# A change to a kernel

A Trainium2 kernel in raw Bass. Each change is traced through the code before it is run; then its result is given, and at the end why.

## The inputs

From the reference program:

~~~python
D_MODEL = 1024
BATCH = 1
SEQ = 256
DEPTH = 2
N_META = 16
CHUNK = 128
PAD = CHUNK
ROPE_THETA = 10000.0
EPS = 1e-6
LB_FLOOR = 1e-30
RET_HEADS = 4
RET_DK = 128
RET_DV = 256
HG_HEADS = 8
HG_DK = 128
HG_DV = 128
DA_HEADS = 8
DA_DH = 64
DA_DV = 2 * DA_DH
N_BRANCH = 3
BRANCH_WIDTH = 1024
D_FF = 2816
CONV_W = 3
Q_BLOCK = 128
MASK_VALUE = -1e30
RET_QK_W = RET_HEADS * RET_DK
RET_V_W = RET_HEADS * RET_DV
HG_K_W = HG_HEADS * HG_DK
HG_V_W = HG_HEADS * HG_DV
DA_QK_W = DA_HEADS * 2 * DA_DH
DA_V_W = DA_HEADS * DA_DV
IN_SPLITS = (RET_QK_W, RET_QK_W, RET_V_W, RET_V_W, HG_K_W, HG_K_W, HG_V_W, HG_V_W, DA_QK_W, DA_QK_W, DA_V_W, N_BRANCH * D_MODEL)
IN_WIDTH = sum(IN_SPLITS)
F32 = jnp.float32
MLA_HEADS = 4
MLA_Q_RANK = 256
MLA_KV_RANK = 128
MLA_NOPE = 64
MLA_ROPE = 32
MLA_V = 64
CONV_WIDTH = 256
CONV_K = 3
DSA_HEADS = 4
DSA_HEAD_DIM = 64
IDX_HEADS = 8
IDX_DIM = 32
DSA_TOPK_MAX = 256
GLA_HEADS = 4
GLA_DK = 32
GLA_DV = 64
GLA_GATE_RANK = 16
GLA_TAU = 16.0
def setup_inputs(seed=0):
    out = dict(first_inputs(seed))
    for name, value in second_inputs(seed + 1).items():
        if name != "x":
            out[name + "_2"] = value
    return out
def setup_inputs(seed=0):
    import zlib
    import numpy as np
    out = dict(_drawn_inputs(seed))
    spreads = {}
    factors = {'mla_q_norm_g_2': 6.956, 'mla_kv_norm_g_2': 3.991, 'gla_b_gate_2': 2.868}
    for name, (base, spread) in spreads.items():
        noise = np.random.default_rng([zlib.crc32(name.encode()), seed]).standard_normal(out[name].shape)
        drawn = base * np.exp(spread * noise) if base else spread * noise
        out[name] = __import__('jax').numpy.asarray(drawn.astype(out[name].dtype))
    for name, factor in factors.items():
        out[name] = (out[name] * factor).astype(out[name].dtype)
    return out
~~~

## The kernel

This version passes the check below. Parts that the changes do not touch are left out, as marked.

~~~python
from contextlib import ExitStack
import concourse.bass as bass
import numpy as np
from concourse import mybir
F32 = mybir.dt.float32
F32R = mybir.dt.float32r
I32 = mybir.dt.int32
ALU = mybir.AluOpType
ACT = mybir.ActivationFunctionType
AXX = mybir.AxisListType.X
P = 128
DEPTH = 2
D_MODEL = 1024
KT = D_MODEL // P
N_META = 16
SEQ = 256
T1 = N_META + SEQ
T2 = SEQ
# ... lines 19 to 24 left out
SLAB = 8
RING = 4
RET_HEADS, HG_HEADS, DA_HEADS = 4, 8, 8
# ... lines 28 to 34 left out
TILES_HG = [("hq", h) for h in range(8)] + [("hf", h) for h in range(8)] + [("hi", h) for h in range(8)] \
# ... lines 36 to 43 left out
TILES_RG = [("rg", h) for h in range(8)]
# ... lines 45 to 47 left out
SLABS1 = -(-BLOCKS1 // (SLAB * RING)) * RING
BLOCKS2 = 207 + 4 * KT * (KT + 2) + KT * KT + 2 * FT * KT + FT * KT
# ... lines 50 to 61 stand in the diff
                  ("lbf", KT)]:
    PAR1[_name] = (_at, _n)
    _at += _n
NPAR1, NPAR1_IN = _at, PAR1["nlam"][0]
PAR2 = {}
_at = 0
for _name, _n in [("gatt", KT), ("gffn", KT), ("gq", 2), ("gkv", 1), ("cw", 6), ("bg", 1), ("ggla", 1)]:
    PAR2[_name] = (_at, _n)
    _at += _n
NPAR2 = _at
# ... lines 72 to 78 stand in the diff
        at, n = CONST[name]
        c[:a.shape[0], at:at + n] = a.reshape(a.shape[0], n)
# ... lines 81 to 108 left out
    put("restart", np.tile((np.arange(T1) % P != 0).astype(np.float32), (P, 1)))
# ... lines 110 to 115 left out
class Signal:
    def __init__(self, sem, known):
        self.sem, self.known, self.count = sem, known, 0
    def done(self, key=0, by=1):
        self.count += by
        self.known[key] = self.count
        return self.sem, by
    def upto(self, key=0):
        return self.sem, self.known.get(key, 1)
# ... lines 125 to 143 left out
def program(nc, x_meta, w1, par1, lb, lam, final1, w2, par2, positions, final2, consts, out, known):
    with ExitStack() as ctx:
        def sb(name, n, dt=F32):
            return ctx.enter_context(nc.sbuf_tensor(name, [P, n], dt))
        def sem(name):
            return ctx.enter_context(nc.semaphore(name))
        psum = ctx.enter_context(nc.psum_tensor("psum", [P, 8, 512], F32))
        x_sb = sb("x_sb", KT * T1)
# ... lines 152 to 156 left out
        ring = sb("ring", RING * SLAB * P)
        ring_hi = sb("ring_hi", RING * SLAB * P, F32R)
        ring_lo = sb("ring_lo", RING * SLAB * P, F32R)
        cst = sb("cst", NCONST)
        par1_sb = sb("par1_sb", DEPTH * NPAR1)
        cur = sb("cur", NPAR1)
        par2_sb = sb("par2_sb", DEPTH * NPAR2)
        fin_sb = sb("fin_sb", 2 * KT)
        small = sb("small", 96)
        tab_sb = sb("tab_sb", 2 * T2)
        pos_sb = sb("pos_sb", T2, I32)
# ... lines 168 to 186 left out
        X1 = x_sb[:, :].rearrange("p (k t) -> p k t", t=T1)
        H1, L1, Q1 = [t[:, :].rearrange("p (k t) -> p k t", t=T1) for t in (hn_hi, hn_lo, hn_sq)]
        H2, L2, Q2 = [t[:, 0:KT * T2].rearrange("p (k t) -> p k t", t=T2) for t in (hn_hi, hn_lo, hn_sq)]
        OUT2 = x_sb[:, 0:KT * T2].rearrange("p (k t) -> p k t", t=T2)
        cosR, sinR, cosD, sinD = const("cosR"), const("sinR"), const("cosD"), const("sinD")
        rotR, rotD, rotM = const("rotR"), const("rotD"), const("rotM")
        ident, ones, ones64 = const("ident"), const("ones"), const("ones64")
        causal, restart, eps, one = const("causal"), const("restart"), const("eps"), const("one")
        retD, lvl = const("retD", T1), const("lvl", P)
# ... lines 196 to 220 left out
        RS, a = view(a, T1)
        LT, _ = view(a, 8, P)
        SQ, a = view(a, 2, T1)
        TMP, a = view(a, 2, T1)
# ... lines 225 to 236 left out
        lb_sb, b = view(0, 2 * KT)
        lb_e, b = view(b, 2 * KT)
        lb_t, b = view(b, KT)
        lam_sb, b = view(b, DEPTH * 4 * 64)
# ... lines 241 to 245 left out
        X2, a = view(0, KT, T2)
        SGM, a = view(a, 2, T2)
        TP2, a = view(a, 2, 2 * T2)
# ... lines 249 to 295 left out
        def par(name, i=0):
            at = PAR1[name][0] + i
            return cur[:, at:at + 1]
        def parb(name, i=0):
            at = PAR2[name][0] + i
            return cur[:, at:at + 1]
        STAGED = [k for k in TILES_HG + TILES_FILL if k[0] in VALUES or k[0] in ROT]
        s1_slot = {k: i % 2 for i, k in enumerate(STAGED)}
        slab_loaded = [sem(f"slab_loaded{i}") for i in range(RING)]
        slab_hi = [sem(f"slab_hi{i}") for i in range(RING)]
        slab_lo = [sem(f"slab_lo{i}") for i in range(RING)]
        slab_free = [sem(f"slab_free{i}") for i in range(RING)]
# ... lines 308 to 314 stand in the diff
        pe_in, act_in, dve_in = sem("pe_in"), sem("act_in"), sem("dve_in")
        def signals(section, names):
# ... lines 317 to 330 stand in the diff
            stream = {"n": 0, "release": None, "layer": None, "first": 0, "per": 0}
            def mm(out_, lhsT, rhs, first, last, done=None):
                i = nc.tensor.matmul(out_, lhsT=lhsT, rhs=rhs, start=first, stop=last)
                if done is not None:
                    i.then_inc(*done)
                elif stream["release"] is not None:
                    i.then_inc(slab_used[stream["release"]], 1)
                    stream["release"] = None
            def weight_block():
                n = stream["n"]
                k = n // SLAB
                if n % SLAB == 0:
                    pe.wait_ge(slab_lo[k % RING], stream["layer"] * stream["per"] + (stream["first"] + k // RING + 1))
# ... lines 344 to 349 left out
            def product(b, key, rhs, tokens, ready=None, ready_lo=None):
# ... lines 351 to 353 left out
                for i, (hi, lo) in enumerate(rhs):
# ... lines 355 to 361 left out
                    else:
                        late.append((w_hi, lo, stream["n"]))
                    mm(ps[:, 0:tokens], w_lo, hi, False, final, b.filled(key) if final else None)
                    if ready_lo is None:
                        through()
                for i, (w_hi, lo, n) in enumerate(late):
# ... lines 368 to 370 left out
                    if n % SLAB == 0:
                        stream["release"] = (n // SLAB - 1) % RING
                b.known[("end", key)] = stream["n"]
            def finish_stream(slabs):
                used = (stream["n"] - 1) // SLAB
                pe.drain().then_inc(slab_used[used % RING], 1)
                stream["release"] = None
                for k in range(used + 1, slabs):
                    pe.wait_ge(slab_lo[k % RING], stream["layer"] * stream["per"] + (stream["first"] + k // RING + 1))
                    pe.sem_inc(slab_used[k % RING])
            def sum_squares(b, key, tiles, tokens, ready, mat=None):
                ps = b.take(pe, key)
                for i, r in enumerate(tiles):
                    pe.wait_ge(*ready[i])
                    final = i == len(tiles) - 1
                    mm(ps[:, 0:tokens], ones if mat is None else mat, r, i == 0, final, b.filled(key) if final else None)
# ... lines 387 to 410 left out
            sq1 = [Q1[:, k, :] for k in range(KT)]
            hn2 = [(H2[:, k, :], L2[:, k, :]) for k in range(KT)]
            sq2 = [Q2[:, k, :] for k in range(KT)]
            def projection(key):
                first = key == ("hq", 0)
                product(b1, key, hn1, T1, [s1["hn"].upto(k) for k in range(KT)] if first else None,
                        [s1["hnlo"].upto(k) for k in range(KT)] if first else None)
            def turn(key):
# ... lines 419 to 422 left out
                elif kind in VALUES:
                    pe.wait_ge(*s1["staged"].upto(key))
                    x = XS[:, s1_slot[key], :]
                    transposes(b1, (kind, h, "turned"),
                               [(slice(0, P), slice(0, P), x[:, 0:P]), (slice(0, P), slice(P, 2 * P), x[:, P:2 * P]),
                                (slice(0, N_META), slice(2 * P, 3 * P), x[:, 2 * P:T1])])
            def project_all(keys, before=None):
                for key in keys:
                    projection(key)
                    if before is not None:
                        turn(before)
                    before = key
                return before
            def merge_a(n, j):
                product(b1, ("mA", n, j), hn1, T1)
            def merge_b(n, j):
# ... lines 439 to 451 stand in the diff
                    for t in range(3):
                        level_products(b1, h, Z, t, HQ[:, h, :], HK[:, h, :])
                    scores(b1, ("cross", h), [
                        (slice(0, P), slice(0, P), Z[:, 3, 0:P], Z[:, 3, P:2 * P]),
                        (slice(0, P), slice(P, P + N_META), Z[:, 8, 0:P], Z[:, 8, 2 * P:T1]),
                        (slice(0, P), slice(P + N_META, P + 2 * N_META), Z[:, 8, P:2 * P], Z[:, 8, 2 * P:T1])])
                    for _ in range(3):
                        last = project_all([fill.pop(0)], last)
                    pe.wait_ge(*s1["att"].upto(("h", h)))
# ... lines 461 to 463 left out
                    for _ in range(2):
                        last = project_all([fill.pop(0)], last)
                    sum_squares(b1, ("ss", "h", h), [SQ[:, 0, :]], T1, [s1["sqh"].upto(h)])
                last = project_all(TILES_RG, last)
                pe.wait_ge(*s1["taken"].upto(TILES_FILL[-3]))
                pe.wait_ge(*s1["valued"].upto(TILES_FILL[-1]))
                for h in range(RET_HEADS):
# ... lines 471 to 476 left out
                    pe.wait_ge(*s1["att"].upto(("r", h)))
# ... lines 478 to 513 left out
                sum_squares(b1, "ss_ffn", sq1, T1, [s1["sq"].upto(("ffn", k)) for k in range(KT)])
# ... lines 515 to 517 left out
                                ready=[s1["hn"].upto(("ffn", k)) for k in range(KT)] if j + half == 0 else None,
                                ready_lo=[s1["hnlo"].upto(("ffn", k)) for k in range(KT)] if j + half == 0 else None)
# ... lines 520 to 528 stand in the diff
                for kt in range(KT):
                    w = [weight_block() for _ in range(blocks)]
                    for c in range(blocks):
                        w_hi, w_lo = w[c]
                        m = min(n, P)
                        for t in range(2):
                            tok = slice(t * P, (t + 1) * P)
                            end = kt == KT - 1
                            dst = ps[t][:, c * P:c * P + m]
                            mm(dst, H2[:, kt, tok], w_hi[:, 0:m], kt == 0 and c == 0, False)
                            mm(dst, L2[:, kt, tok], w_hi[:, 0:m], False, False)
# ... lines 540 to 565 left out
            def values2(kind, h, V):
# ... lines 567 to 569 left out
                mm(ps[r, 0:T2], V[:, 0, h * 64:h * 64 + 64] if V is not VS else V[:, 0, :], SS[:, h % 2, 0:T2], True, False)
                mm(ps[r, P:T2], V[:, 1, h * 64:h * 64 + 64] if V is not VS else V[:, 1, :], SS[:, h % 2, T2:3 * P], False, True,
                   b2.filled(key) if h % 2 or kind == "g" else None)
            def index_scores(i):
# ... lines 574 to 576 left out
                for c in range(4):
                    r = slice(32 * c, 32 * c + 32)
# ... lines 579 to 588 stand in the diff
                    product(b2, key, hn2, T2)
                sum_squares(b2, "ss_q", [SQ2[:, i, :] for i in range(2)], T2, [s2["evac"].upto(k) for k in ("cq0", "cq1")])
                sum_squares(b2, "ss_kv", [SQ2[:, 2, :]], T2, [s2["evac"].upto("ckv")])
                for key in ("cx0", "cx1", "qs0", "qs1"):
# ... lines 593 to 640 left out
                for g in range(GLA_HEADS):
# ... lines 642 to 649 left out
                    pe.wait_ge(*s2["att"].upto(g))
# ... lines 651 to 667 left out
                sum_squares(b2, "ss_ffn", sq2, T2, [s2["sq"].upto(("ffn", k)) for k in range(KT)])
# ... lines 669 to 671 left out
                                ready=[s2["hn"].upto(("ffn", k)) for k in range(KT)] if j + half == 0 else None,
                                ready_lo=[s2["hnlo"].upto(("ffn", k)) for k in range(KT)] if j + half == 0 else None)
# ... lines 674 to 682 stand in the diff
                i = nc.scalar.activation(out_, in_, func, **kw)
                if done is not None:
                    i.then_inc(*done)
                return i
            feeder = {"fed": 0, "slabs": 0, "layer": None, "first": 0}
            def feed_slab():
                k = feeder["fed"]
                feeder["fed"] = k + 1
                slot = slice((k % RING) * SLAB * P, (k % RING + 1) * SLAB * P)
                turn = feeder["layer"] * (feeder["slabs"] // RING) + (feeder["first"] + k // RING + 1)
                act.wait_ge(slab_used[k % RING], turn)
                act.wait_ge(slab_loaded[k % RING], turn * 16)
                nc.scalar.activation(ring_hi[:, slot], ring[:, slot], ACT.Copy).then_inc(slab_hi[k % RING], 1)
            def feed(b, key):
                target = (b.known.get(("end", key), 1) - 1) // SLAB + 3
                while feeder["fed"] <= min(target, feeder["slabs"] - 1):
                    feed_slab()
# ... lines 700 to 706 left out
            def squares(s, tag, src, dst, ready=None, after=None):
                for k in range(KT):
                    if ready is not None:
                        feed(*after(k))
                        act.wait_ge(*ready(k))
                    op(dst[:, k, :], src[:, k, :], ACT.Square, s["sq"].done((tag, k) if tag else k))
            def log_exp_table():
                nc.scalar.preload_act_table_set("natural_log_exp_and_others")
            def inverse_root(s, b, key, width, tokens, free=None, table=True):
                if table:
                    log_exp_table()
                act.wait_ge(*b.full(key))
                if free is not None:
                    act.wait_ge(*free)
                op(RS[:, 0:tokens], b.of(key)[:, 0:tokens], ACT.Ln, b.free(key), scale=1.0 / width, bias=eps)
                nc.scalar.drain()
                op(RS[:, 0:tokens], RS[:, 0:tokens], ACT.Exp, s["rs"].done(key), scale=-0.5)
            def stage(key):
# ... lines 725 to 737 left out
                else:
                    i = STAGED.index(key)
                    if i >= 2:
                        two = STAGED[i - 2]
                        act.wait_ge(*(b1.full(two + ("turned",)) if two[0] in VALUES else s1["taken"].upto(two)))
# ... lines 743 to 767 left out
            def square_output(key, e):
                kind, h = key[0], key[1] // (2 if key[0] == "r" else 1)
                last = (kind, h - 1) if h else {"r": ("h", 7), "d": ("r", 3)}.get(kind)
                if last is not None:
                    act.wait_ge(*b1.full(("ss",) + last))
# ... lines 773 to 789 left out
            def da_exp(h):
                for i, n in enumerate([P, P, N_META]):
# ... lines 792 to 796 left out
            def da_turned(h):
                act.wait_ge(*b1.full(("dt", h)))
                ps = b1.of(("dt", h))
                op(S0[:, :], ps[:, 0:T1], ACT.Copy)
# ... lines 801 to 811 stand in the diff
            for slot in range(RING):
                act.sem_inc(slab_used[slot])
            with act.Fori(0, DEPTH) as layer:
# ... lines 815 to 822 stand in the diff
                    if key == ("hi", 1):
                        act.wait_ge(*s1["f_in"].upto())
                        log_exp_table()
# ... lines 826 to 864 left out
                squares(s1, "ffn", X1, Q1, lambda k: s1["x"].upto(("wo", k)), lambda k: (b1, ("wo", k)))
                inverse_root(s1, b1, "ss_ffn", D_MODEL, T1, s1["normed"].upto(("d", 7)))
                for j in range(FT):
                    if j >= 2:
                        act.wait_ge(*s1["ff"].upto(j - 2))
                    for half, dst in enumerate((CG, CV)):
                        act.wait_ge(*b1.full(("ff", j, half)))
                        f = half * FT + j
                        op(dst[:, j % 2, :], b1.of(("ff", j, half))[:, 0:T1], ACT.Identity,
                           s1["conv"].done((j, half)), scale=par("cw", 2 * 2 * FT + f), bias=par("cb", f))
# ... lines 875 to 887 stand in the diff
                op(dst, b2.of(key)[rows, cols], func, b2.free(key) if last else None, **kw)
                if signal:
                    nc.scalar.drain().then_inc(*s2["evac"].done(key))
                feed(b2, key)
# ... lines 892 to 904 left out
            def merge_sigmoid2(n, j):
# ... lines 906 to 911 left out
                feed(b2, ("mA", n, j))
            def index_relu(i):
                for c in range(4):
                    seq = 4 * i + c
                    if seq >= 2:
                        act.wait_ge(*s2["used"].upto(seq - 2))
                    copy2(("ix", i, c), REL[:, seq % 2, 0:2 * (i + 1) * P], cols=slice(0, 2 * (i + 1) * P), signal=False,
                          func=ACT.Relu, scale=32 ** -0.5)
# ... lines 920 to 929 stand in the diff
                    copy2(key, CQ[:, i, :] if i < 2 else CKV[:, :])
                copy2("kr", KR[MLA_NOPE:MLA_QK, :], rows=slice(MLA_NOPE, MLA_QK))
                for i in range(2):
                    copy2(f"cb{i}", SB[:, i, :])
# ... lines 934 to 939 stand in the diff
                for h in range(MLA_HEADS):
# ... lines 941 to 945 left out
                copy2("ks", KS[0:64, :], rows=slice(0, 64), last=False, signal=False)
# ... lines 947 to 1004 left out
                squares(s2, "ffn", X2, Q2, lambda k: s2["x"].upto(("wo", k)), lambda k: (b2, ("wo", k)))
                inverse_root(s2, b2, "ss_ffn", D_MODEL, T2, s2["normed"].upto(1))
                for j in range(FT):
                    act.wait_ge(*b2.full(("ff", j, 0)))
                    if j >= 2:
                        act.wait_ge(*s2["ff"].upto(j - 2))
# ... lines 1011 to 1024 stand in the diff
            def fence(done=None):
                i = V.drain()
                if done is not None:
                    i.then_inc(*done)
            def split(src, hi, lo):
                V.tensor_copy(hi, src)
# ... lines 1031 to 1037 stand in the diff
                for k in range(KT):
                    t = tmp[:, k % 2, 0:tokens]
                    V.scalar_tensor_tensor(t, src[:, k, :], gains(k), RS[:, 0:tokens], ALU.mult, ALU.mult)
                    V.drain()
                    V.tensor_tensor(dst[1][:, k, :], t, dst[0][:, k, :].bitcast(F32), ALU.subtract)\
                        .then_inc(*s["hnlo"].done(tag(k)))
# ... lines 1044 to 1059 left out
            def mask_levels(b, h, t, dst):
                if t < 2:
                    for g in range(2):
                        dve.wait_ge(*b.full(("lv", h, t, g)))
                        V.tensor_tensor(LT[:, 4 * g:4 * g + 4, :], b.of(("lv", h, t, g)).rearrange("p (a b) -> p a b", b=P),
                                        lvl[:, 4 * g:4 * g + 4, :], ALU.mult).then_inc(*b.free(("lv", h, t, g)))
                    V.drain()
                    V.tensor_reduce(dst, LT[:, :, :].rearrange("p a b -> p b a"), AXX, ALU.add)
                else:
                    n = N_META
                    dve.wait_ge(*b.full(("lv", h, t, 0)))
                    V.tensor_tensor(LT[0:n, 0:5, 0:n], b.of(("lv", h, t, 0))[0:n, 0:5 * n].rearrange("p (a b) -> p a b", b=n),
                                    lvl[0:n, 3:8, 0:n], ALU.mult).then_inc(*b.free(("lv", h, t, 0)))
# ... lines 1073 to 1075 left out
            def square_output(h):
                dve.wait_ge(*b1.full(("o", "h", h)))
                if h > 0:
                    dve.wait_ge(*b1.full(("ss", "h", h - 1)))
# ... lines 1080 to 1105 left out
            def hg_weights(h):
# ... lines 1107 to 1112 left out
                V.tensor_copy(S1[:, P:P + N_META], ps[:, P + N_META:P + 2 * N_META]).then_inc(*b1.free(("cross", h)))
                fence(s1["att"].done(("h", h)))
            def normalise(kind, h):
                dve.wait_ge(*s1["rs"].upto(("ss", kind, h)))
# ... lines 1117 to 1153 left out
            def merge(n, j):
                dve.wait_ge(*s1["sigm"].upto((n, j)))
                dve.wait_ge(*b1.full(("mB", n, j)))
                first = n == MERGE1[0]
# ... lines 1158 to 1165 left out
            def retention_weights(h):
                dve.wait_ge(*b1.full(("rs", h, 0)))
                V.tensor_tensor(S0[:, :], b1.of(("rs", h, 0))[:, 0:T1], retD[:, h, :], ALU.mult).then_inc(*b1.free(("rs", h, 0)))
                dve.wait_ge(*b1.full(("rs", h, 1)))
                ps = b1.of(("rs", h, 1))
                V.tensor_tensor(S1[:, :], ps[:, 0:P + N_META], retD[:, h, 0:P + N_META], ALU.mult)
                V.tensor_tensor(S2[32:32 + N_META, :], ps[0:N_META, P + N_META:P + 2 * N_META], retD[0:N_META, h, 0:N_META],
                                ALU.mult).then_inc(*b1.free(("rs", h, 1)))
# ... lines 1174 to 1202 left out
            def conv(j, half):
# ... lines 1204 to 1208 left out
                V.scalar_tensor_tensor(dst[:, 1:T1], ps[:, 0:T1 - 1], par("cw", 2 * FT + f), dst[:, 1:T1], ALU.mult, ALU.add)
                V.drain()
                V.scalar_tensor_tensor(dst[:, 2:T1], ps[:, 0:T1 - 2], par("cw", f), dst[:, 2:T1], ALU.mult, ALU.add)\
                    .then_inc(*b1.free(key))
            def add_to_x(b, s, X, key, j, tokens):
# ... lines 1214 to 1220 stand in the diff
            lam3 = lam_sb[:, :].rearrange("p (l a b d) -> p l a b d", l=DEPTH, a=2, b=2)
            V.tensor_tensor(lam_t[:, :].rearrange("p (l a d) -> p l a d", l=DEPTH, a=2), lam3[:, :, :, 0, :],
# ... lines 1223 to 1225 left out
            for l in range(DEPTH):
                V.tensor_tensor(lbe2[:, l, :], lb2[:, l, :], lb_t[:, 0:KT], ALU.subtract)
            fence(s0["dve"].done("lb"))
            V.tensor_copy(angs[:, T2:2 * T2], pos_sb[:, :])
            V.drain()
            V.tensor_scalar(angs[:, 0:T2], angs[:, T2:2 * T2], const("invM"), None, ALU.mult)
# ... lines 1232 to 1243 left out
            dve.wait_ge(*s0["act"].upto("exp"))
# ... lines 1245 to 1262 left out
            for l in range(DEPTH):
# ... lines 1264 to 1269 left out
            dve.wait_ge(*s0["act"].upto("sin"))
            V.tensor_copy(sinM, angs[:, 0:T2])
            V.tensor_tensor(cosM, angs[:, T2:2 * T2], angs[:, T2:2 * T2], ALU.mult)
# ... lines 1273 to 1282 stand in the diff
                        dve.wait_ge(*s1["lnf"].upto())
                        for h in range(HG_HEADS):
                            V.tensor_tensor_scan(HC[:, h, :], restart[:, :], HC[:, h, :], 0.0, ALU.mult, ALU.add)
                        fence(s1["cum"].done())
# ... lines 1287 to 1331 left out
                for j in range(FT):
# ... lines 1333 to 1342 left out
                    fence(s1["ff"].done(j))
                for j in range(KT):
                    add_to_x(b1, s1, X1, ("down", j), j, T1)
                dve.wait_ge(layer_end, 2 * layer + 2)
                dve.sem_inc(dve_in)
                for x in list(s1.values()):
# ... lines 1349 to 1359 stand in the diff
                dve.wait_ge(*b2.full((kind, "sc", h)))
                ps, s = b2.of((kind, "sc", h)), SC2[:, h % 2, :]
                if kind == "m":
                    V.scalar_tensor_tensor(s[:, 0:P], ps[:, 0:P], MLA_QK ** -0.5, causal[:, 2 * P:3 * P], ALU.mult, ALU.add)
                    V.scalar_tensor_tensor(s[:, P:3 * P], ps[:, P:3 * P], MLA_QK ** -0.5, causal[:, P:3 * P], ALU.mult, ALU.add)\
# ... lines 1365 to 1383 left out
            def merge_two(n, j):
                dve.wait_ge(*s2["sigm"].upto((n, j)))
                dve.wait_ge(*b2.full(("mB", n, j)))
                first = n == MERGE2[0]
# ... lines 1388 to 1400 left out
            def best_keys(i):
# ... lines 1402 to 1410 left out
                V.tensor_tensor(BS[:, i * P:i * P + kn], row, causal[:, (2 - i) * P:(2 - i) * P + kn], ALU.add)
                V.drain()
            with dve.Fori(0, DEPTH) as layer:
# ... lines 1414 to 1420 stand in the diff
                    V.scalar_tensor_tensor(CQ[:, i, :], CQ[:, i, :], parb("gq", i), RS[:, 0:T2], ALU.mult, ALU.mult)
                V.drain()
                split(CQ[:, :, :], CQS[0][:, :, :], CQS[1][:, :, :])
                fence(s2["cqn"].done())
                dve.wait_ge(*s2["rs"].upto("ss_kv"))
                V.scalar_tensor_tensor(CKV[:, :], CKV[:, :], parb("gkv"), RS[:, 0:T2], ALU.mult, ALU.mult)
                V.drain()
                split(CKV[:, :], CKS[0], CKS[1])
                fence(s2["ckn"].done())
# ... lines 1430 to 1449 left out
                V.tensor_tensor(TP2[r, 1, 0:T2], b2.of("kturn")[r, 0:T2], sM, ALU.mult).then_inc(*b2.free("kturn"))
# ... lines 1451 to 1471 left out
                for i in range(2):
                    kn = (i + 1) * P
                    dst = IS[:, i * P:i * P + kn]
                    for c in range(4):
# ... lines 1476 to 1483 left out
                        V.drain().then_inc(*s2["used"].done(seq))
# ... lines 1485 to 1493 left out
                V.tensor_scalar(GC[:, :], b2.of("gl")[:, 0:T2], parb("bg"), None, ALU.add).then_inc(*b2.free("gl"))
# ... lines 1495 to 1530 left out
                for g in range(GLA_HEADS):
                    dve.wait_ge(*b2.full(("m", "o", 1) if g < 2 else ("g", "o", g - 2)))
                    for t, cols in ((0, slice(0, P)), (1, slice(T2, T2 + P))):
                        for gg in range(2):
                            dve.wait_ge(*b2.full(("lv", g, t, gg)))
                            V.tensor_tensor(LT2[:, 4 * gg:4 * gg + 4, :],
                                            b2.of(("lv", g, t, gg)).rearrange("p (a b) -> p a b", b=P),
                                            lvl[:, 4 * gg:4 * gg + 4, :], ALU.mult).then_inc(*b2.free(("lv", g, t, gg)))
# ... lines 1539 to 1548 left out
                    if g % 2:
                        p = g // 2
                        dve.wait_ge(*s2["rs"].upto(("ssg", p)))
# ... lines 1552 to 1572 left out
                for j in range(FT):
# ... lines 1574 to 1578 left out
                    V.tensor_tensor(TP2[:, 1, 0:T2], TP2[:, 0, 0:T2], b2.of(("ff", j, 1))[:, 0:T2], ALU.mult)\
                        .then_inc(*b2.free(("ff", j, 1)))
                    V.drain()
                    split(TP2[:, 1, 0:T2], FF2[0][:, j, :], FF2[1][:, j, :])
                    fence(s2["ff"].done(j))
                for j in range(KT):
                    add_to_x(b2, s2, X2, ("down", j), j, T2)
                dve.wait_ge(layer_end, 2 * layer + 2 * DEPTH + 2)
                dve.sem_inc(dve_in)
                for x in list(s2.values()):
# ... lines 1589 to 1596 stand in the diff
        @block.gpsimd
        def _(pool):
            with pool.Fori(0, DEPTH * (SLABS1 + SLABS2) // RING) as r:
                for slot in range(RING):
                    at = slice(slot * SLAB * P, (slot + 1) * SLAB * P)
                    pool.wait_ge(slab_hi[slot], r + 1)
                    nc.gpsimd.tensor_tensor(ring_lo[:, at], ring[:, at], ring_hi[:, at].bitcast(F32), ALU.subtract)\
                        .then_inc(slab_lo[slot], 1)
# ... lines 1605 to 1623 stand in the diff
                                     w[bass.ds(r * RING + slot, 1), :, :].rearrange("a p n -> p (a n)"))\
                            .then_inc(slab_loaded[slot], 16)
            sp.wait_ge(*se["x"].upto())
            sp.dma_start(out, x_sb[:, 0:KT * T2]).then_inc(out_written, 16)
            sp.wait_ge(out_written, 16)
# ... lines 1629 to 1631 left out
def packed(blocks, slabs):
    a = np.zeros((slabs * SLAB, P, P), np.float32)
# ... lines 1634 to 1732 left out
~~~

## The check

Each version is built for the chip and then run in the instruction-level simulator with its race detector on. The run must end, and the outputs must be finite and agree with the reference within bounds. A version can fail by a data race, a semaphore race, a deadlock, NaN or inf, wrong values, a read of memory that it has not written, or a refusal by the build. The simulator fills memory that was never written with NaN and refuses most reads of bytes that still belong to an earlier tile.

## Change 1, to the kernel above

~~~diff
--- before.py
+++ after.py
@@ -50,12 +50,13 @@
 SLABS2 = -(-BLOCKS2 // (SLAB * RING)) * RING
 CONST = {}
 _at = 0
-for _name, _n in [("cosR", T1), ("sinR", T1), ("cosD", T1), ("sinD", T1), ("rotR", P), ("rotD", P), ("rotM", P),
-                  ("retD", RET_HEADS * T1), ("lvl", 8 * P), ("causal", 3 * P), ("ident", P), ("ones", P),
-                  ("ones64", P), ("restart", T1), ("invM", 1), ("eps", 1), ("one", 1)]:
+for _name, _n in [("ones", P), ("invM", 1), ("eps", 1), ("one", 1), ("cosR", T1), ("sinR", T1), ("cosD", T1), ("sinD", T1), ("rotR", P), ("rotD", P), ("rotM", P),
+                  ("retD", RET_HEADS * T1), ("lvl", 8 * P), ("causal", 3 * P), ("ident", P),
+                  ("ones64", P), ("restart", T1)]:
     CONST[_name] = (_at, _n)
     _at += _n
 NCONST = _at
+NFIRST = CONST["cosR"][0]
 PAR1 = {}
 _at = 0
 for _name, _n in [("gmix", KT), ("gffn", KT), ("cw", 3 * 2 * FT), ("cb", 2 * FT), ("sub", 1), ("nlam", 1), ("omlb", KT),
@@ -72,7 +73,7 @@
 ROUND = 12582912.0
 TWO_PI = [6.28125, 0.0019350051879882812, 3.0199157663446432e-07]
 ARENA = 27736
-N_INPUTS = 9
+N_PARAMS = 7
 def constants():
     c = np.zeros((P, NCONST), np.float32)
     def put(name, a):
@@ -308,7 +309,9 @@
         slab_used = [sem(f"slab_used{i}") for i in range(RING)]
         bank_full = [sem(f"bank_full{i}") for i in range(8)]
         bank_free = [sem(f"bank_free{i}") for i in range(8)]
-        inputs_in = sem("inputs_in")
+        x_in = sem("x_in")
+        params_in = sem("params_in")
+        consts_in = sem("consts_in")
         out_written = sem("out_written")
         layer_begin = sem("layer_begin")
         layer_end = sem("layer_end")
@@ -317,14 +320,14 @@
             return {n: Signal(sem(section + "_" + n), known.setdefault((section, n), {})) for n in names.split()}
         def banks(section):
             return Banks(psum, bank_full, bank_free, known.setdefault((section, "banks"), {}))
-        s0 = signals("start", "act dve")
+        s0 = signals("start", "act dve sq rs")
         s1 = signals("one", "sq rs sqh hn hnlo yb staged taken valued sig_f f_in lnf cum e1 sg gated zdiff zexp z att sqo normed "
                      "sco expd w tr y sigm conv ff x")
         s2 = signals("two", "sq rs hn hnlo evac cqn ckn krn qm km oc sg gated gz gez gl gcum zdiff zexp z att sqo normed "
                      "sc expd w tr o relu used y sigm sigf ff x os gls yb")
         sm = signals("middle", "sq rs x")
-        se = signals("end", "sq rs x")
-        b1, b2, bm, be = banks("one"), banks("two"), banks("middle"), banks("end")
+        se = signals("end", "x")
+        b0, b1, b2, bm = banks("start"), banks("one"), banks("two"), banks("middle")
         block = ctx.enter_context(nc.Block())
         @block.tensor
         def _(pe):
@@ -439,13 +442,15 @@
                 step = [("h", k) if n == 1 else ("r", k // 2) if n == 0 else ("d", k) for k in range(KT)]
                 product(b1, ("mB", n, j), [(BR[n][0][:, k, :], BR[n][1][:, k, :]) for k in range(KT)], T1,
                         ready=[s1["normed"].upto(step[k]) for k in range(KT)] if j == 0 else None)
-            pe.wait_ge(inputs_in, 16 * N_INPUTS)
+            pe.wait_ge(x_in, 16 * 2)
+            sum_squares(b0, "ss", sq1, T1, [s0["sq"].upto(k) for k in range(KT)])
             with pe.Fori(0, DEPTH) as layer:
                 pe.wait_ge(layer_begin, layer + 1)
                 pe.sem_inc(pe_in)
                 stream.update(n=0, release=None, layer=layer, first=0, per=SLABS1 // RING)
-                sum_squares(b1, "ss_mix", sq1, T1, [s1["sq"].upto(("mix", k)) for k in range(KT)])
-                last = project_all(TILES_HG)
+                last = project_all(TILES_HG[:2])
+                pe.wait_ge(consts_in, 16)
+                last = project_all(TILES_HG[2:], last)
                 fill = list(TILES_FILL)
                 for h in range(HG_HEADS):
                     pe.wait_ge(*s1["z"].upto(h))
@@ -520,9 +525,10 @@
                 for j in range(KT):
                     product(b1, ("down", j), [(FF[0][:, k, :], FF[1][:, k, :]) for k in range(FT)], T1,
                             ready=[s1["ff"].upto(k) for k in range(FT)] if j == 0 else None)
+                sum_squares(b1, "ss_next", sq1, T1, [s1["sq"].upto(("next", k)) for k in range(KT)])
                 finish_stream(SLABS1)
                 pe.drain().then_inc(layer_end, 1)
-            sum_squares(bm, "ss", [Q1[:, k, N_META:T1] for k in range(KT)], T2, [sm["sq"].upto(k) for k in range(KT)])
+            sum_squares(bm, "ss", sq2, T2, [sm["sq"].upto(k) for k in range(KT)])
             def token_major(keys, n):
                 ps = [b2.take(pe, key) for key in keys]
                 blocks = max(1, n // P)
@@ -579,10 +585,9 @@
                     scores(b2, ("ix", i, c), [(slice(0, P), slice(g * kn, (g + 1) * kn), IQ[r, g, i * P:(i + 1) * P],
                                                IK[r, 0:kn]) for g in range(2)])
             with pe.Fori(0, DEPTH) as layer:
-                pe.wait_ge(layer_begin, layer + DEPTH + 2)
+                pe.wait_ge(layer_begin, layer + DEPTH + 1)
                 pe.sem_inc(pe_in)
                 stream.update(n=0, release=None, layer=layer, first=DEPTH * SLABS1 // RING, per=SLABS2 // RING)
-                sum_squares(b2, "ss_att", sq2, T2, [s2["sq"].upto(("att", k)) for k in range(KT)])
                 product(b2, "cq0", hn2, T2, [s2["hn"].upto(("att", k)) for k in range(KT)],
                         [s2["hnlo"].upto(("att", k)) for k in range(KT)])
                 for key in ("cq1", "ckv", "kr", "cb0", "cb1", "cc0", "cc1"):
@@ -674,9 +679,9 @@
                 for j in range(KT):
                     product(b2, ("down", j), [(FF2[0][:, k, :], FF2[1][:, k, :]) for k in range(FT)], T2,
                             ready=[s2["ff"].upto(k) for k in range(FT)] if j == 0 else None)
+                sum_squares(b2, "ss_next", sq2, T2, [s2["sq"].upto(("next", k)) for k in range(KT)])
                 finish_stream(SLABS2)
                 pe.drain().then_inc(layer_end, 1)
-            sum_squares(be, "ss", sq2, T2, [se["sq"].upto(k) for k in range(KT)])
         @block.scalar
         def _(act):
             def op(out_, in_, func, done=None, **kw):
@@ -801,11 +806,14 @@
                 op(S1[:, :], ps[:, T1:T1 + P + N_META], ACT.Copy)
                 op(S2[64:64 + N_META, :], ps[0:N_META, T1 + P + N_META:T1 + P + 2 * N_META], ACT.Copy, b1.free(("dt", h)))
                 nc.scalar.drain().then_inc(*s1["tr"].done(h))
-            act.wait_ge(inputs_in, 16 * N_INPUTS)
+            act.wait_ge(x_in, 16 * 2)
+            squares(s0, None, X1, Q1)
+            log_exp_table()
             act.wait_ge(*s0["dve"].upto("lb"))
             op(lb_e[:, :], lb_e[:, :], ACT.Exp)
             op(lam_e[:, :], lam_e[:, :], ACT.Exp)
             nc.scalar.drain().then_inc(*s0["act"].done("exp"))
+            inverse_root(s0, b0, "ss", D_MODEL, T1, table=False)
             act.wait_ge(*s0["dve"].upto("ang"))
             op(angs[:, :], angs[:, :], ACT.Sin)
             nc.scalar.drain().then_inc(*s0["act"].done("sin"))
@@ -815,8 +823,6 @@
                 begin_stream(layer, SLABS1, 0)
                 act.wait_ge(layer_begin, layer + 1)
                 act.sem_inc(act_in)
-                squares(s1, "mix", X1, Q1)
-                inverse_root(s1, b1, "ss_mix", D_MODEL, T1)
                 before = None
                 for key in TILES_HG:
                     before = stage_all([key], before)
@@ -875,13 +881,13 @@
                         feed(b1, ("ff", j, half))
                     act.wait_ge(*s1["gated"].upto(("ff", j)))
                     op(SG[:, j % 2, :], CG[:, j % 2, :], ACT.Sigmoid, s1["sg"].done(("ff", j)))
-                for j in range(KT):
-                    feed(b1, ("down", j))
+                squares(s1, "next", X1, Q1, lambda k: s1["x"].upto(("down", k)), lambda k: (b1, ("down", k)))
+                inverse_root(s1, b1, "ss_next", D_MODEL, T1)
                 finish_stream()
                 act.drain().then_inc(layer_end, 1)
-            act.wait_ge(layer_begin, DEPTH + 1)
             for k in range(KT):
-                op(Q1[:, k, N_META:T1], X1[:, k, N_META:T1], ACT.Square, sm["sq"].done(k))
+                act.wait_ge(*sm["x"].upto(k))
+                op(Q2[:, k, :], X2[:, k, :], ACT.Square, sm["sq"].done(k))
             inverse_root(sm, bm, "ss", D_MODEL, T2)
             def copy2(key, dst, rows=slice(0, P), cols=slice(0, T2), last=True, signal=True, func=ACT.Copy, **kw):
                 act.wait_ge(*b2.full(key))
@@ -920,10 +926,8 @@
                     nc.scalar.drain().then_inc(*s2["relu"].done(seq))
             with act.Fori(0, DEPTH) as layer:
                 begin_stream(layer, SLABS2, DEPTH * SLABS1 // RING)
-                act.wait_ge(layer_begin, layer + DEPTH + 2)
+                act.wait_ge(layer_begin, layer + DEPTH + 1)
                 act.sem_inc(act_in)
-                squares(s2, "att", X2, Q2)
-                inverse_root(s2, b2, "ss_att", D_MODEL, T2)
                 for i, key in enumerate(("cq0", "cq1", "ckv")):
                     act.wait_ge(*b2.full(key))
                     op(SQ2[:, i, :], b2.of(key)[:, 0:T2], ACT.Square)
@@ -934,6 +938,8 @@
                 for i in range(2):
                     copy2(f"cc{i}", SI[:, i, :])
                 inverse_root(s2, b2, "ss_q", 2 * P, T2, s2["hn"].upto(("att", KT - 1)))
+                feed(b2, "cx0")
+                feed(b2, "cx1")
                 inverse_root(s2, b2, "ss_kv", P, T2, s2["cqn"].upto(), table=False)
                 for i in range(2):
                     copy2(f"qs{i}", QS[:, i, :])
@@ -1011,14 +1017,10 @@
                     op(SGM[:, j % 2, :], b2.of(("ff", j, 0))[:, 0:T2], ACT.Sigmoid, s2["sigf"].done(j))
                     feed(b2, ("ff", j, 0))
                     feed(b2, ("ff", j, 1))
-                for j in range(KT):
-                    feed(b2, ("down", j))
+                squares(s2, "next", X2, Q2, lambda k: s2["x"].upto(("down", k)), lambda k: (b2, ("down", k)))
+                inverse_root(s2, b2, "ss_next", D_MODEL, T2)
                 finish_stream()
                 act.drain().then_inc(layer_end, 1)
-            act.wait_ge(layer_begin, 2 * DEPTH + 2)
-            for k in range(KT):
-                op(Q2[:, k, :], X2[:, k, :], ACT.Square, se["sq"].done(k))
-            inverse_root(se, be, "ss", D_MODEL, T2)
         @block.vector
         def _(dve):
             V = nc.vector
@@ -1031,7 +1033,8 @@
                 V.drain()
                 return V.tensor_tensor(lo, src, hi.bitcast(F32), ALU.subtract)
             def norm(s, sums, src, gains, dst, tokens, tmp, tag):
-                dve.wait_ge(*s["rs"].upto(sums))
+                if sums is not None:
+                    dve.wait_ge(*s["rs"].upto(sums))
                 for k in range(KT):
                     V.scalar_tensor_tensor(dst[0][:, k, :], src[:, k, :], gains(k), RS[:, 0:tokens], ALU.mult, ALU.mult)\
                         .then_inc(*s["hn"].done(tag(k)))
@@ -1214,7 +1217,8 @@
                 dve.wait_ge(*b.full(key))
                 V.tensor_tensor(X[:, j, :], X[:, j, :], b.of(key)[:, 0:tokens], ALU.add).then_inc(*b.free(key))
                 fence(s["x"].done(key))
-            dve.wait_ge(inputs_in, 16 * N_INPUTS)
+            dve.wait_ge(params_in, 16 * N_PARAMS)
+            dve.wait_ge(x_in, 16 * 2)
             lb2 = lb_sb[:, :].rearrange("p (l k) -> p l k", k=KT)
             lbe2 = lb_e[:, :].rearrange("p (l k) -> p l k", k=KT)
             V.tensor_tensor(lb_t[:, 0:KT], lb2[:, 0, :], lb2[:, 1, :], ALU.max)
@@ -1273,10 +1277,14 @@
             V.drain()
             V.tensor_scalar(cosM, cosM, -2.0, 1.0, ALU.mult, ALU.add)
             V.drain()
+            dve.wait_ge(*s0["rs"].upto("ss"))
+            for x in bank_full + bank_free:
+                dve.sem_clear(x)
             with dve.Fori(0, DEPTH) as layer:
                 V.tensor_copy(cur[:, 0:NPAR1], par1_sb[:, bass.ds(layer * NPAR1, NPAR1)])
                 fence((layer_begin, 1))
-                norm(s1, "ss_mix", X1, lambda k: par("gmix", k), (H1, L1), T1, TMP, lambda k: k)
+                norm(s1, None, X1, lambda k: par("gmix", k), (H1, L1), T1, TMP, lambda k: k)
+                dve.wait_ge(consts_in, 16)
                 for key in TILES_HG:
                     settle(key)
                     if key == ("hi", 1):
@@ -1349,11 +1357,10 @@
                     dve.sem_clear(x.sem)
                 for x in bank_full + bank_free:
                     dve.sem_clear(x)
-            fence((layer_begin, 1))
+            for k in range(KT):
+                V.scalar_tensor_tensor(X2[:, k, :], X1[:, k, N_META:T1], fin_sb[:, k:k + 1], RS[:, N_META:T1], ALU.mult, ALU.mult)\
+                    .then_inc(*sm["x"].done(k))
             dve.wait_ge(*sm["rs"].upto("ss"))
-            for k in range(KT):
-                V.scalar_tensor_tensor(X2[:, k, :], X1[:, k, N_META:T1], fin_sb[:, k:k + 1], RS[:, 0:T2], ALU.mult, ALU.mult)
-            V.drain()
             for x in bank_full + bank_free:
                 dve.sem_clear(x)
             def attention_masked(kind, h):
@@ -1414,7 +1421,7 @@
                 V.tensor_copy(cur[:, 0:NPAR2], par2_sb[:, bass.ds(layer * NPAR2, NPAR2)])
                 V.memset(KR[0:MLA_NOPE, :], 0.0)
                 fence((layer_begin, 1))
-                norm(s2, "ss_att", X2, lambda k: parb("gatt", k), (H2, L2), T2, TP2, lambda k: ("att", k))
+                norm(s2, None, X2, lambda k: parb("gatt", k), (H2, L2), T2, TP2, lambda k: ("att", k))
                 dve.wait_ge(*s2["rs"].upto("ss_q"))
                 dve.wait_ge(*s2["evac"].upto("cq1"))
                 for i in range(2):
@@ -1589,8 +1596,6 @@
                     dve.sem_clear(x.sem)
                 for x in bank_full + bank_free:
                     dve.sem_clear(x)
-            fence((layer_begin, 1))
-            dve.wait_ge(*se["rs"].upto("ss"))
             for k in range(KT):
                 V.scalar_tensor_tensor(OUT2[:, k, :], X2[:, k, :], fin_sb[:, KT + k:KT + k + 1], RS[:, 0:T2], ALU.mult, ALU.mult)
             fence(se["x"].done())
@@ -1605,19 +1610,22 @@
                     nc.gpsimd.drain().then_inc(slab_free[slot], 1)
         @block.sync
         def _(sp):
-            sp.dma_start(x_sb[:, :], x_meta).then_inc(inputs_in, 16)
-            sp.dma_start(cst[:, :], consts).then_inc(inputs_in, 16)
-            sp.dma_start(par1_sb[:, :].rearrange("p (l n) -> p l n", n=NPAR1)[:, :, 0:NPAR1_IN], par1).then_inc(inputs_in, 16)
-            sp.dma_start(lb_sb, lb).then_inc(inputs_in, 16)
-            sp.dma_start(lam_sb, lam.to_broadcast([P, DEPTH * 256])).then_inc(inputs_in, 16)
-            sp.dma_start(fin_sb[:, 0:KT], final1).then_inc(inputs_in, 16)
-            sp.dma_start(fin_sb[:, KT:2 * KT], final2).then_inc(inputs_in, 16)
-            sp.dma_start(par2_sb[:, :], par2).then_inc(inputs_in, 16)
-            sp.dma_start(pos_sb[:, :], positions.to_broadcast([P, T2])).then_inc(inputs_in, 16)
+            sp.dma_start(x_sb[:, :], x_meta).then_inc(x_in, 16)
+            sp.dma_start(cst[:, 0:NFIRST], consts[:, 0:NFIRST]).then_inc(x_in, 16)
+            sp.dma_start(par1_sb[:, :].rearrange("p (l n) -> p l n", n=NPAR1)[:, :, 0:NPAR1_IN], par1).then_inc(params_in, 16)
+            sp.dma_start(lb_sb, lb).then_inc(params_in, 16)
+            sp.dma_start(lam_sb, lam.to_broadcast([P, DEPTH * 256])).then_inc(params_in, 16)
+            sp.dma_start(fin_sb[:, 0:KT], final1).then_inc(params_in, 16)
+            sp.dma_start(fin_sb[:, KT:2 * KT], final2).then_inc(params_in, 16)
+            sp.dma_start(par2_sb[:, :], par2).then_inc(params_in, 16)
+            sp.dma_start(pos_sb[:, :], positions.to_broadcast([P, T2])).then_inc(params_in, 16)
             for slot in range(RING):
                 sp.sem_inc(slab_free[slot])
-            for w, slabs, rounds in ((w1, SLABS1, 0), (w2, SLABS2, DEPTH * SLABS1 // RING)):
-                with sp.Fori(0, DEPTH * slabs // RING) as r:
+            for slot in range(RING):
+                sp.dma_start(ring[:, slot * SLAB * P:(slot + 1) * SLAB * P], w1[slot, :, :]).then_inc(slab_loaded[slot], 16)
+            sp.dma_start(cst[:, NFIRST:NCONST], consts[:, NFIRST:NCONST]).then_inc(consts_in, 16)
+            for w, slabs, rounds, first in ((w1, SLABS1, 0, 1), (w2, SLABS2, DEPTH * SLABS1 // RING, 0)):
+                with sp.Fori(first, DEPTH * slabs // RING) as r:
                     for slot in range(RING):
                         sp.wait_ge(slab_free[slot], r + (rounds + 1))
                         sp.dma_start(ring[:, slot * SLAB * P:(slot + 1) * SLAB * P],
~~~

### Trace

1. The hunks, in order.
- CONST reorder: `ones`, `invM`, `eps`, `one` become columns 0..130 of `cst`; `NFIRST` = 128+3 = 131.
- `N_INPUTS` 9 becomes `N_PARAMS` 7; `inputs_in` becomes `x_in`, `params_in`, `consts_in`.
- Signals: `s0` gains `sq rs`, `se` keeps `x`; `b0` is added and `be` dropped.
- PE: a first sum of squares on `b0`, `ss_mix` and `ss_att` gone, `ss_next` at both layer ends, a `consts_in` wait after two tiles, `bm` over `sq2`, `layer_begin` target DEPTH+1.
- ACT: the matching squares and inverse roots, two new feeds, and `sm` squares of `X2`.
- DVE: `norm(s, None, ...)`, new bank clears, `X2` made from the last `RS`.
- SP: split loads, first ring turn before the constants, loop start `first`.

2. Input counts. `x_in` gets `x_sb` and `cst[:, 0:NFIRST]`: 2·16 = 32, and the waits are for 32. `params_in` gets par1, lb, lam, final1, final2, par2, positions: 7·16 = 112, and DVE waits for 112. `consts_in` gets one DMA, and the waits are for 16. The Trainium skill on DMA says only the full count proves that all data landed; every wait is for the full sum. Closed.

3. Who reads what before `consts_in`? The prelude PE reads `ones` and `Q1`; `ones` is in the first 131 columns. ACT reads `eps`, also there. DVE reads `const("invM")`, after both of its waits. DVE's first norm reads `X1`, `cur`, `RS` and no other constant. PE runs `project_all(TILES_HG[:2])`, which turns only `("hq", 0)`; the opening of `turn` is left out, but the printed branch that moves data is for VALUES kinds. The remainder continues with `project_all(TILES_HG[2:], last)`, so the order of projections and turns is unchanged. ACT has no `consts_in` wait; the constants it is seen to use are first-group. Printed accesses are covered, and the late DMA writes columns from 131 up, disjoint from those reads.

4. Weight ring. Turn 0 now loads `w1[slot, :, :]`, a [P, SLAB·P] slab, with no wait on an untouched ring. SP has raised each `slab_free` to 1; Pool's drain makes it 2. The loop starts at r = 1 and waits r+1 = 2, then loads index 4+slot. `slab_loaded` goes 16, then 32, matching ACT's `turn * 16`. The `w2` loop starts at 0 and waits rounds+1, as before. No turn is skipped or doubled.

5. Can the prelude deadlock? ACT squares, then waits `lb`; DVE reaches `lb` without ACT. ACT runs Exp, signals `exp`, then waits `b0`'s bank, filled by PE from `s0["sq"]`. ACT then waits `ang`, which DVE makes from positions; if that comes after DVE's `exp` wait, `exp` is already signalled. DVE waits `s0["rs"]` last. No cycle.

6. Prelude bank semaphores. The `b0` matmul raises `bank_full`; ACT waits it; Ln raises `bank_free`; after a drain, Exp raises `rs`. DVE waits `rs` and clears all sixteen. PE's first `b1` use follows `layer_begin`, raised by a fence after the clears, and ACT's first `b1` wait follows it too. Clears are ordered on both sides. The first bank reuse also follows the Ln read.

7. Does writing `RS` in the prelude hit `lb_sb`, `lam_sb` or `angs`, all arena views counted from 0? The offset of `RS` is in left-out lines. `RS` cannot lie within `X2`'s columns 0..2047, since the old code read `RS` while writing `X2`. The printed prelude views take 16+16+8+512 = 552, and `angs` 512 more; the rest is not printed. Nothing shown makes an overlap.

8. Section one, layer end. ACT's `squares(... "next" ...)` first feeds `("down", k)`, then waits `x ("down", k)`. Feeding up to the ending slab + 2 needs use of the slab before the ending one, which PE releases on entering the ending slab. PE's down products wait on DVE's FF work and fed slabs only. PE then runs `ss_next` before `finish_stream`, ACT takes the inverse root, then finishes its stream. ACT's last feeds need PE's finishing drain, which follows `ss_next`; that needs only squares already issued. Progress holds.

9. Is `Q1` or `RS` overwritten early? `Q1`'s earlier reader `ss_ffn` finished before ACT passed `b1.full("ss_ffn")`. `RS`'s readers in the ffn norm precede the down additions on DVE; ACT's Ln follows all of those through the squares. PE's FF reads also precede the `ss_next` completion, since the Trainium skill says matmuls complete in program order. `RS` is written before ACT's drain raises `layer_end`, for which DVE waits before the next norm. That replaces the dropped `rs` wait, and `s1["rs"]` is cleared only after it.

10. Middle. The last `RS` holds 1/rms per token over D_MODEL, so `RS[:, N_META:T1]` is exactly the factor the old separate pass computed. DVE writes `X2[:, k]` and raises `sm["x"]`; ACT squares into `Q2`; PE sums on `bm`; ACT overwrites `RS[:, 0:T2]` only after all eight squares, hence after all eight DVE reads. The `bm` matmuls follow the loop's clears through `sm["x"]` and `sm["sq"]`, replacing the removed `layer_begin` fence. ACT waits `sm["x"]` before looking at a bank, so no stale value is met. DVE waits `sm rs` before clearing.

11. `layer_begin` now counts 1, 2 in section one and 3, 4 in section two; `layer + DEPTH + 1` gives 3 and 4. `layer_end` still gains two per layer. Closed.

12. Section two start. Layer 0 uses the `RS` of `X2` from `sm`; layer 1 that of `ss_next`. The `KR` memset now falls between writing and reading `RS`. `KR` stays in use while `RS` takes `ss_q` and `ss_kv`, so the two cannot share bytes. The second loop of `norm` also reads `RS`; `ss_q` comes after `cq0`, which awaits every `hnlo`, so that write is late enough.

13. New feeds of `cx0`, `cx1`. If each projection is one eight-block slab, `cx0` is slab 8 and its feed runs to 11, needing slab 7 released by `cx0`'s first matmul. Slabs 8 to 10 were fed by `cc1`. PE's `ss_kv` needs only `evac` of `ckv`, already signalled; with round-robin over eight banks the needed ones were freed by copies. `cx1` likewise needs slab 8, released on entering slab 9. No cycle appears.

14. End. DVE's `OUT2` uses `RS` from the last `ss_next`, covered by `layer_end`; `X2` was fenced by each `add_to_x`; SP waits `se["x"]`. The removed `be` has no printed user left. Semaphores grow by two for inputs, two in `s0`, minus two in `se`, which is small.

15. Weighing. No printed access, count or clear fails. The riskiest new access is `RS` crossing the layer boundary without an `rs` wait; `dve.wait_ge(layer_end, 2 * layer + 2)` after ACT's drain closes it. The residual doubt is the unprinted arena offset of `RS` in the prelude. The forecast is a pass.

Verdict before the run: it passes the check (chance of passing: 86 in 100).

### Result

The version failed with a data race.

~~~text
RaceCondition: Single-core race (core 0)
WRITE(ring_hi) without proper synchronization with prior op READ(ring_hi) which is PE instruction #8762, but this WRITE is only synchronized with PE instructions through #8761.
Prior Instruction I-4117 :  PE Matmult out=[dt.float32@psum_set+2560:[[4096, 128], [1, 272]]] in=[dt.float32r@arena_r_50_set+8704:[[27736, 128], [1, 272]], dt.float32r@ring_hi_set+1024:[[4096, 128], [1, 128]]] start_tensor_calc=False stop_tensor_calc=False tile_size=(128, 128) tile_position=(0, 0) 
Current Instruction I-11902 : ACT Activation wait:S[slab_loaded1]>=R[Activation_tmp_11896] out=[dt.float32r@ring_hi_set+1024:[[4096, 128], [1, 1024]]] in=[dt.float32@ring_set+1024:[[4096, 128], [1, 1024]], 0, 1, 0] func=ActivationFunctionType.Copy  update:S[slab_hi1]++1
~~~

## Trying a fix

ACT's `feed_slab` overwrites slot 1 of `ring_hi` (offset 1024) while PE matmul #8762 still reads it; ACT is ordered only after #8761. The message prints the `slab_loaded1` wait; the protecting count is `slab_used[1]`. Section one's streams come in multiples of KT=8 blocks, so the last product likely ends a slab (by the widths, slab 197, slot 1) and leaves `stream["release"]` set, since `through()` runs after its final `mm`. The change puts `ss_next` before `finish_stream`: its first matmul takes that release, then the drain increments the same semaphore again. One count too many lets later refills pass a turn early. The last slab must be released once. Clearing the pending release before the sum leaves that to the drain, without moving the sum past padding waits. Section two gets the same guard.

~~~diff
--- before.py
+++ after.py
@@ -526,4 +526,5 @@
                     product(b1, ("down", j), [(FF[0][:, k, :], FF[1][:, k, :]) for k in range(FT)], T1,
                             ready=[s1["ff"].upto(k) for k in range(FT)] if j == 0 else None)
+                stream["release"] = None
                 sum_squares(b1, "ss_next", sq1, T1, [s1["sq"].upto(("next", k)) for k in range(KT)])
                 finish_stream(SLABS1)
@@ -680,4 +681,5 @@
                     product(b2, ("down", j), [(FF2[0][:, k, :], FF2[1][:, k, :]) for k in range(FT)], T2,
                             ready=[s2["ff"].upto(k) for k in range(FT)] if j == 0 else None)
+                stream["release"] = None
                 sum_squares(b2, "ss_next", sq2, T2, [s2["sq"].upto(("next", k)) for k in range(KT)])
                 finish_stream(SLABS2)
~~~

The sum no longer increments `slab_used`, so `finish_stream` supplies the only release of the last slab and each layer adds the same count per slot. No deadlock should follow: the feeds before `ss_next` reach three slabs past the ending one and need only earlier slabs. In section two BLOCKS2 is 1119, seven past a slab boundary, so nothing should be pending there. The remaining risk is a fault in the middle or section two that the race hid. Chance of passing: 87 in 100.

The patched version passed the check.

The pass confirms that one payment too many of `slab_used` was the fault. The patch cures it and gives up neither an overlap nor a part of the change; it was not run on a chip. The block total of section one rests on left-out lines, as the try's "likely" admits, and its slab number does not follow from the printed widths. Those give 832 blocks for the input projections, and 192 for the three branch outputs, 64 for `wo`, 352 for the two FF halves and 176 for the downs, if each product takes its full width. That makes 1616 blocks, so the last slab would be 201, not 197. Both lie in slot 1, and both totals end on a slab boundary, so the cause is the same. The guard in section two was not tested alone, and at 1119 blocks it should find nothing to clear. No other place to mend is shown.

## Why change 1 failed

The rule that decides is one release per slab use. It comes from the code: a matmul without `done` pays a pending release, and `finish_stream` pays the last slab without looking whether one is pending. Before the change `finish_stream` followed the last product at once, so its drain paid and the pending release was dropped. A chip would be harmed too: `slab_used` is what guards `ring_hi` against PE reads (not run).

The trace in hindsight. Step 8 stopped short: "PE then runs `ss_next` before `finish_stream` ... Progress holds". It asked only whether the order could deadlock, and assumed that moving matmuls ahead of `finish_stream` left the `slab_used` counts alone. Following `stream["release"]` through the printed `mm`, with 8·22 = 176 blocks for the downs and multiples of 8 for the other visible products, would have raised the double payment.

Step 4 declared "No turn is skipped or doubled" after counting only `slab_free` and `slab_loaded`; for the loads that holds, for `slab_used` it was never counted. Step 15's "No printed access, count or clear fails" is therefore false.

Step 8 also says feeding goes to "the ending slab + 2"; the code has `// SLAB + 3` with `<=`, so it is +3, as step 13 uses. Its "ACT's last feeds need PE's finishing drain" is wrong as well, without harm: `SLABS1` is rounded up to a multiple of `RING`, so the ending slab + 3 reaches the last slab, and the feed for `("down", 7)` needs at most the slab before the ending one to be released.

Step 13 says that slab 7 is released by `cx0`'s first matmul. Under its own count of one slab per projection, the release is pending after `cc1`, and the first matmul of `ss_q`, which carries no `done`, pays it before `cx0` begins. That is harmless there, since the release is paid once and no `finish_stream` follows, but it shows a sum of squares spending a pending release.

To carry over. When matmuls are moved between the last weight product and the end of its stream, follow any pending release they may spend, and count the increments per slab use at the final block count, especially when it ends on a slab boundary.
